# A change to a kernel

A Trainium2 kernel in Tile for eight cores. Each change is traced through the code before it is run; then its result is given, and at the end why.

## The inputs

From the reference program:

~~~python
D_MODEL = 2048
BATCH = 1
SEQ = 256
DEPTH = 1
PLE_DIM = 256
MIX_WIDTH = D_MODEL
HG_KEY = 128
HG_VAL = 128
HG_WIDTH = MIX_WIDTH // 2
HG_HEADS = HG_WIDTH // HG_KEY
ATT_HEAD_DIM = 128
ATT_WIDTH = MIX_WIDTH - HG_WIDTH
ATT_HEADS = ATT_WIDTH // ATT_HEAD_DIM
DILATED_BRANCHES = ((128, 1), (512, 4), (2048, 16))
ATT_BLOCK = 128
CHUNK = 64
D_FF = 5632
CONV_WIDTH = 3
EPS = 1e-6
IN_SIZES = (HG_WIDTH, HG_WIDTH, HG_WIDTH, HG_WIDTH, ATT_WIDTH, ATT_WIDTH, ATT_WIDTH)
IN_COLS = sum(IN_SIZES)
MEM_LEN = 256
HEAD_DIM = 128
N_CONV_GROUPS = 4
CONV_W = N_CONV_GROUPS * HEAD_DIM
CONV_K = 31
N_FOX_HEADS = 8
FOX_W = N_FOX_HEADS * HEAD_DIM
N_MEM_HEADS = 4
MEM_W = N_MEM_HEADS * HEAD_DIM
MIX_W = CONV_W + FOX_W + MEM_W
Q_BLOCK = 128
FORGET_BIAS_INIT = 2.0
D_IN = 3 * CONV_W + 4 * FOX_W + N_FOX_HEADS + 2 * MEM_W
_drawn_inputs = setup_float32
def setup_float32(seed=0):
    out = dict(first_inputs(seed))
    for name, value in second_inputs(seed + 1).items():
        if name != "x":
            out[name + "_2"] = value
    return out
def setup_float32(seed=0):
    import zlib
    import numpy as np
    out = dict(_drawn_inputs(seed))
    spreads = {}
    factors = {'conv_b': 3.489,
     'mem_2': 3.391,
     'norm_g_2': 4.972,
     'mem_norm_g_2': 8.0,
     'b_f_2': 64.0,
     'conv_b_2': 39.043,
     'conv_ln_g_2': 42.152,
     'conv_ln_b_2': 171.871,
     'w_mem_kv_2': 3.228}
    for name, (base, spread) in spreads.items():
        noise = np.random.default_rng([zlib.crc32(name.encode()), seed]).standard_normal(out[name].shape)
        drawn = base * np.exp(spread * noise) if base else spread * noise
        out[name] = __import__('jax').numpy.asarray(drawn.astype(out[name].dtype))
    for name, factor in factors.items():
        out[name] = (out[name] * factor).astype(out[name].dtype)
    return out
def setup_inputs():
    return {k: jnp.asarray(v).astype(jnp.bfloat16) for k, v in setup_float32(0).items()}
~~~

## The kernel

This version passes the check below. Parts that the changes do not touch are left out, as marked.

~~~python
import contextlib
import numpy as np
import ml_dtypes
import concourse.bass as bass
from concourse import mybir
F = mybir.ActivationFunctionType
ALU = mybir.AluOpType
AX = mybir.AxisListType
ET = mybir.EngineType
BF, F16, F32, U16 = mybir.dt.bfloat16, mybir.dt.float16, mybir.dt.float32, mybir.dt.uint16
EPS = 1e-6
NEG = -1e30
SCALE = 128 ** -0.5
def input_shard_spec():
    c = ("core_a", "core_b", "hbm")
    last2, last3 = (None, c), (None, None, c)
    return {
        "w_in": last3, "w_out": last3, "w_pg": last3, "w_pe": last3, "w_out_2": last3,
        "ln_mix_post": last2, "ln_ffn_post": last2,
        "norm_g_2": last2, "final_g_2": (c,), "mem_norm_g_2": last2,
        "mem_2": last3, "w_down": (None, c, None), "w_mem_kv_2": (None, c, None),
        "conv_w_2": last3, "conv_b_2": last2, "conv_ln_g_2": last2, "conv_ln_b_2": last2,
        "w_conv_pw_2": last3, "hgrn_norm": last2,
    }
# ... lines 25 to 44 left out
def kernel(tc, ins, outs):
    nc = tc.nc
    V, A, P, T, S = nc.vector, nc.scalar, nc.gpsimd, nc.tensor, nc.sync
    GROUP = [list(range(8))]
# ... lines 49 to 51 left out
    HV = [slice(0, 128), slice(128, 256)]
    SYNC = mybir.DependencyInfo(mybir.DependencyClass.Sync, mybir.DependencyReason.DATA)
    with tc.sbuf_pool(name="w", bufs=1) as wp, tc.sbuf_pool(name="wz", bufs=1) as wz, \
# ... lines 55 to 60 left out
        def sb(shape, dt=F16, tag=None, pool=None):
            pool = ap if pool is None else pool
            cnt[0] += 1
            nm = tag or f"t{cnt[0]}"
            return pool.tile(shape, dt, name=nm, tag=nm)
        def reuse(pool, size):
            at = [0]
            def make(shape, dt=F16):
                cnt[0] += 1
                n = int(np.prod(shape[1:])) * (4 if dt == F32 else 2)
                t = pool.tile(shape, dt, name=f"z{cnt[0]}", tag=f"z{cnt[0]}", offset=at[0])
                at[0] += (n + 31) // 32 * 32
                assert at[0] <= size, at
                return t
            return make
# ... lines 76 to 83 left out
        def reuse2(pool, start, size):
            at = [start]
            def make(shape, dt=F16):
                cnt[0] += 1
                n = int(np.prod(shape[1:])) * (4 if dt == F32 else 2)
                t = pool.tile(shape, dt, name=f"z{cnt[0]}", tag=f"z{cnt[0]}", offset=at[0])
                at[0] += (n + 31) // 32 * 32
                assert at[0] <= start + size, at
                return t
            return make
        def bank(dt=F32, n=512):
            return ps.tile([128, n], dt, name="b", tag="b")
        def load(out, in_, after=None):
            d = S.dma_start(out=out, in_=in_)
            if after is not None:
                tc.add_manual_dep(d.ins, after.ins.name, SYNC, reason="bulk load behind an exchange")
            return d
        def rows(src, n, pool=None, after=None):
            t = (pool or sb)([128, n], BF)
            load(t[:], src.rearrange("(o n) -> o n", o=1).to_broadcast([128, n]), after)
            return t
# ... lines 105 to 114 left out
        def pload(out, in_):
            pl.append((out, in_))
# ... lines 117 to 132 left out
        w_in = wz.tile([128, 16, 896], BF, name="w_in", tag="w_in", offset=0)
# ... lines 134 to 149 left out
        w_out = wo.tile([128, 16, 256], BF, name="w_out", tag="w_out", offset=0)
        wov = ins["w_out"][0].rearrange("(k p) c -> p k c", p=128)
        xo = db([128, 2, 256], BF)
        load(xo[:], ins["x"][0, :, ds(pid * 256, 256)].rearrange("(h p) c -> p h c", p=128))
        wpost = rows(ins["ln_mix_post"][0, :], 256, db)
        wfpre = rows(ins["ln_ffn_pre"][0, ds(pid * 256, 256)], 256, db)
        load(w_out[:, :8], wov[:, :8])
        w_pg = sb([128, 16, 256], BF, pool=wp)
        pgv = ins["w_pg"][0].rearrange("(k p) c -> p k c", p=128)
        def load_pg(k, after):
            load(w_pg[:, 4 * k:4 * k + 4], pgv[:, 4 * k:4 * k + 4], after)
# ... lines 161 to 165 left out
        ea_ = [sb([128, 2, 8, 128], tag=f"e1{j}") for j in range(2)]
        eat = [ea_[0][:, h] for h in range(2)]
        erc = [ea_[1][:, h] for h in range(2)]
        st1s = [db([128, 1], F32) for _ in range(2)]
        st1 = [db([128, 8], F32) for _ in range(2)]
# ... lines 171 to 180 left out
        MQ = db([128, 7, 256])
        MK = db([128, 7, 256])
# ... lines 183 to 185 left out
        def send(cc, i, dst, src, rearrange=None):
            kw = dict(rearrange=rearrange) if rearrange else dict(repeat="R p f -> S p R f")
            dst = dst.unsqueeze(2) if len(dst.shape) == 2 else dst
            inc = cc.remote_dma_broadcast_einops(dst, src, remote_sem=cc.sems[i], **kw)
            return cc.wait_inc(cc.sems[i], inc, acquire=[dst])
        def power(m, w=1):
            r = sb([128, w], F32)
            P.tensor_tensor(r[:], m, nhalf[:, :1].to_broadcast([128, w]), ALU.pow)
            return r
        def rstd(sums, n, w=1):
            m = sb([128, w], F32)
            V.tensor_scalar(m[:], sums, 1.0 / n, EPS, ALU.mult, ALU.add)
            return power(m[:], w)
        def rstd8(st, n=2048.0):
            m = sb([128, 1], F32)
            t = sb(list(st.shape), F32, tag=f"rs{len(st.shape)}")
            V.tensor_scalar(t[:], st, 1.0 / n, EPS, ALU.mult, ALU.add, accum_out=m[:])
            return power(m[:])
        def warm(n, o=None):
            o = bank()[:, :128] if o is None else o
            for i in range(n):
                T.matmul(o, wk[:], wk[:], start=True, stop=True)
        def spread(r):
            b = bank()
            T.matmul(b[:, :128], r[:, 0:1].to_broadcast([128, 128]), eye32[:], start=True, stop=True)
            t = sb([128, 128], F32)
            A.activation(t[:], b[:, :128], F.Copy)
            return t
# ... lines 214 to 222 left out
        if True:
# ... lines 224 to 238 left out
            def xtr(hh, j, b):
                for k in range(8):
                    T.transpose(b[:, k * 128:k * 128 + 128], xb[hh][:, (8 * j + k) * 128:(8 * j + k + 1) * 128], eyeb[:])
                xps[hh, j] = b
# ... lines 243 to 247 left out
            def evac(hh, j, a, e):
                V.tensor_tensor(xT[:, 8 * j + a:8 * j + e, HV[hh]], xps[hh, j][:, a * 128:e * 128].rearrange("p (k t) -> p k t", t=128),
                                lnm[:, 8 * j + a:8 * j + e].unsqueeze(2).to_broadcast([128, e - a, 128]), ALU.mult)
            def evac_a(hh, j):
                for k in range(8):
                    m = A.activation(xT[:, 8 * j + k, HV[hh]], xps[hh, j][:, k * 128:k * 128 + 128], F.Copy, scale=lnm[:, 8 * j + k:8 * j + k + 1])
                return m
# ... lines 255 to 258 left out
            def squares(j, last):
                for hh in range(2):
                    c = slice(j * 1024, j * 1024 + 1024)
                    q = A.activation(junk[:, c], xb[hh][:, c], F.Square, accum_out=ss[hh][:, j:j + 1])
                    tc.add_manual_dep(q.ins, last.ins.name, SYNC, reason="after the copies")
                return q
# ... lines 265 to 272 left out
            KS = 12
            def in_mm(u, k):
                T.matmul(acc[u][:, :256], w_in[:, k, u * 128:u * 128 + 128], xT[:, k], start=k == 0, stop=k == 15)
# ... lines 276 to 312 left out
            def seg(s):
                return a2r[:, ds((pid + 8 * s) // 7, 1), :].rearrange("p o t -> p (o t)")
            w_up = wu.tile([128, 16, 1024], BF, name="w_up", tag="w_up", offset=0)
            w_up2 = wu.tile([128, 16, 384], BF, name="w_up2", tag="w_up2", offset=32768)
            uv = ins["w_up"][0].rearrange("(k p) c -> p k c", p=128)
            UC = [(0, 384), (384, 704), (704, 1024), (1024, 1408)]
            def load_up(i, k, after):
                a, e = UC[i]
                o = a if a < 704 else a + 5632 - 704
                dst = w_up[:, 4 * k:4 * k + 4, a:e] if i < 3 else w_up2[:, 4 * k:4 * k + 4]
                return load(dst, uv[:, 4 * k:4 * k + 4, ds(pid * 704 + o, e - a)], after)
            load(w_out[:, 8:], wov[:, 8:], lastu)
            for k in range(4):
                load_up(0, k, lastu)
            for k in range(2):
                load_up(1, k, lastu)
            w_pe = sb([128, 2, 256], BF, pool=wp)
            pb = sb([128, 2, 256], BF)
            mks = fb0([128, 2, 8, 194])
            for m in range(2):
                for n in range(2):
                    b = bank()
                    for a in range(2):
                        T.matmul(b[:], memT[:, a, m * 128:m * 128 + 128], wkv[:, a, n * 512:n * 512 + 512], start=a == 0, stop=a == 1)
                    if n == 0:
                        V.tensor_copy(mks[:, m, :, :128].rearrange("p (h e) c -> p h e c", e=2),
                                      b[:].rearrange("p (h o c) -> p h o c", h=4, o=1).to_broadcast([128, 4, 2, 128]))
                    else:
                        A.activation(mks[:, m, :, 128:192], b[:].rearrange("p (d c) -> p d c", d=8), F.Copy)
                V.tensor_scalar(mks[:, m, :, 192:194], msq[:, m:m + 1].unsqueeze(2).to_broadcast([128, 8, 2]), 1.0 / 2048, 0.0, ALU.mult, ALU.add)
            order.__exit__(None, None, None)
            order = tc.manual_schedule()
            order.__enter__()
            th = zb([128, 2, 256], F32)
            Qb = zb([128, 9, 256])
            Kb = zb([128, 8, 256])
            fx = zb([128, 256])
            A.activation(th[:, 0], seg(1), F.Tanh, scale=0.5)
            A.activation(th[:, 1], seg(0), F.Tanh, scale=0.5)
            tm = zb([128, 2, 3, 128])
            tmb = []
            for hh in range(2):
                b = bank(F16, 1024)
                for j, s in enumerate((2, 3, 6)):
                    T.transpose(b[:, j * 128:j * 128 + 128], seg(s)[:, HV[hh]], eye16)
                tmb.append(b)
            aqs = zb([128, 256])
            V.tensor_scalar(aqs[:], seg(4), SCALE, None, ALU.mult)
            sc = []
            for hh in range(2):
                nk = 128 * (hh + 1)
                b = bank()
                base = 0 if hh == 0 else 256
                T.matmul(b[:, :nk], eyeb[:], kbf[:, base:base + nk], start=True, stop=False)
                T.matmul(b[:, :nk], eyeb[:], kbf[:, base + nk:base + 2 * nk], start=False, stop=False)
                T.matmul(b[:, :nk], aqs[:, HV[hh]], seg(5)[:, :nk], start=False, stop=True)
                sc.append(b)
            V.tensor_scalar(fx[:], th[:, 0], 0.5, 0.5, ALU.mult, ALU.add)
            V.tensor_scalar(Kb[:, 0], th[:, 0], -0.25, 0.25, ALU.mult, ALU.add)
            Tl = [fx]
            def level(l):
                nb = 128 >> l
                Tv = Tl[-1][:].rearrange("p (b e) -> p b e", e=2)
                H = 1 << l
                if l < 6:
                    Tn = zb([128, nb])
                    V.tensor_tensor(Tn[:], Tv[:, :, 0], Tv[:, :, 1], ALU.mult)
                    Tl.append(Tn)
                def side(t, e):
                    return t.rearrange("p (b e h) -> p b e h", e=2, h=H)[:, :, e]
                A.activation(side(MQ[:, l], 1), Tv[:, :, 0:1].to_broadcast([128, nb, H]), F.Copy)
                A.activation(side(MK[:, l], 0), Tv[:, :, 1:2].to_broadcast([128, nb, H]), F.Copy)
            def qstep(l):
                V.tensor_tensor(Qb[:, l + 2], Qb[:, l + 1], MQ[:, l], ALU.mult)
            def kstep(l, eng):
                eng.tensor_tensor(Kb[:, l + 1], Kb[:, l], MK[:, l], ALU.mult)
            level(0)
            V.scalar_tensor_tensor(Qb[:, 0], th[:, 1], 1.0, seg(0), ALU.add, ALU.mult)
            level(1)
            V.tensor_tensor(Qb[:, 1], Qb[:, 0], fx[:], ALU.mult)
            mxs, prs, dens = [], [], []
            def sm_max(hh):
                mx = sb([128, 1], F32)
                V.tensor_reduce(mx[:], sc[hh][:, :128 * (hh + 1)], AX.X, ALU.max, negate=True)
                mxs.append(mx)
            for l in range(2):
                kstep(l, P)
            qstep(0)
            level(2)
            kstep(2, P)
            qstep(1)
            level(3)
            sm_max(0)
            qstep(2)
            level(4)
            sm_max(1)
            qstep(3)
            level(5)
            qstep(4)
            level(6)
            kstep(3, V)
            qstep(5)
            kstep(4, V)
            qstep(6)
            kstep(5, V)
            kstep(6, V)
            V.tensor_scalar(hgn[:], hgn[:], 0.5, None, ALU.mult)
            for hh in range(2):
                A.activation(tm[:, hh], tmb[hh][:, :384].rearrange("p (j c) -> p j c", j=3), F.Copy)
            for hh in range(2):
                nk = 128 * (hh + 1)
                pr = zb([128, nk])
                den = sb([128, 1], F32)
                A.activation(pr[:], sc[hh][:, :nk], F.Exp, bias=mxs[hh][:], accum_out=den[:])
                prs.append(pr)
                dens.append(den)
            gw = zb([128, 2, 128], F32)
            tg = zb([128, 2, 128], F32)
            A.activation(tg[:], tm[:, :, 1], F.Tanh, scale=0.5)
            gh = zb([128, 2, 128], F32)
            def sm_norm(hh):
                V.reciprocal(dens[hh][:], dens[hh][:])
                P.tensor_scalar(prs[hh][:], prs[hh][:], dens[hh][:], None, ALU.mult)
            sms = [zb([128, 7, 128]) for _ in range(2)]
            def rec_scores(hh):
                o = 128 * hh
                b = bank()
                for j in range(4):
                    T.matmul(b[:, j * 128:j * 128 + 128], Kb[:, max(j - 1, 0), HV[hh]], Qb[:, j, HV[hh]], start=True, stop=True)
                b0 = b
                b = bank()
                for j in range(2):
                    T.matmul(b[:, j * 128:j * 128 + 128], Kb[:, 3 + j, HV[hh]], Qb[:, 4 + j, HV[hh]], start=True, stop=True)
                T.matmul(b[:, 256:384], wm[:, :128], eyeb[:], start=True, stop=False)
                for i in range(2):
                    T.matmul(b[64 * i:64 * i + 32, 288 + 64 * i:320 + 64 * i], Kb[:, 5, o + 64 * i:o + 64 * i + 32],
                             Qb[:, 6, o + 64 * i + 32:o + 64 * i + 64], start=False, stop=False)
                T.matmul(b[:64, 320:384], Kb[:, 6, o:o + 64], Qb[:, 7, o + 64:o + 128], start=False, stop=False)
                T.matmul(b[:, 256:384], wm[:, :128], eyeb[:], start=False, stop=True)
                V.tensor_tensor(sms[hh][:, :4], b0[:].rearrange("p (j t) -> p j t", j=4), k16[:, :512].rearrange("p (j t) -> p j t", j=4), ALU.mult)
                A.activation(sms[hh][:, 6], b[:, 256:384], F.Copy)
                V.tensor_tensor(sms[hh][:, 4:6], b[:, :256].rearrange("p (j t) -> p j t", j=2), k16[:, 512:768].rearrange("p (j t) -> p j t", j=2), ALU.mult)
            def rec_out(hh):
                b = bank()
                for j in range(7):
                    T.matmul(b[:, :128], sms[hh][:, j], tm[:, hh, 0], start=j == 0, stop=hh == 0 and j == 6)
                if hh == 1:
                    T.matmul(b[:, :128], sx[:], tm[:, 0, 0], start=False, stop=True)
                ss = sb([128, 1], F32)
                A.activation(junk2[:, :128], b[:, :128], F.Square, accum_out=ss[:])
                return b, rstd(ss[:], 128.0)
            def rec_norm(hh, br):
                b, r = br
                oh = zb([128, 128])
                V.scalar_tensor_tensor(oh[:], b[:, :128], r[:], gw[:, hh], ALU.mult, ALU.mult)
                return oh
            def rec_send(hh, oh):
                warm(5, wb[hh][:, 256:384])
                b = bank(F16, 1024)
                T.transpose(b[:, :128], oh[:], eye16)
                V.tensor_copy(erc_s[hh][:], b[:, :128])
                send(cc, 3 + hh, erc[hh], erc_s[hh][:])
            def att_T(hh):
                nk = 128 * (hh + 1)
                b = bank(F16, 1024)
                for j in range(hh + 1):
                    T.transpose(b[:, j * 128:j * 128 + 128], prs[hh][:, j * 128:j * 128 + 128], eye16)
                pT2 = zb([128, nk])
                A.activation(pT2[:], b[:, :nk], F.Copy)
                return pT2
            def att_out(hh, pT2):
                b = bank()
                if hh == 0:
                    warm(6, b[:, 384:])
                for j in range(hh + 1):
                    T.matmul(b[:, :128], tm[:, j, 2], pT2[:, j * 128:j * 128 + 128], start=j == 0, stop=j == hh)
                A.activation(eat_s[hh][:], b[:, :128], F.Copy)
                send(cc, 1 + hh, eat[hh], eat_s[hh][:])
            for m in range(2):
                send(cc, 11 + m, mkr[:, m], mks[:, m], "R P S F -> S P R F")
            P.tensor_tensor(gh[:], tm[:, :, 1], hgn[:].unsqueeze(1).to_broadcast([128, 2, 128]), ALU.mult)
            rec_scores(0)
            sm_norm(0)
            sm_norm(1)
            rec_scores(1)
            b = bank()
            T.matmul(b[:, :128], Kb[:, 7, :128], Qb[:, 8, 128:], start=True, stop=True)
            sx = zb([128, 128])
            A.activation(sx[:], b[:, :128], F.Copy)
            V.scalar_tensor_tensor(gw[:], tg[:], 1.0, gh[:], ALU.add, ALU.mult)
            ro0 = rec_out(0)
            oh0 = rec_norm(0, ro0)
            pT0 = att_T(0)
            ro1 = rec_out(1)
            pT1 = att_T(1)
            att_out(0, pT0)
            att_out(1, pT1)
            oh1 = rec_norm(1, ro1)
            mw = zb([128, 2, 256], F32)
            wb = [bank() for _ in range(2)]
            def mix(hh, j):
                for c in range(8):
                    marks["m", hh, j] = T.matmul(wb[hh][:, :256], (erc, eat)[j][hh][:, c], w_out[:, 8 * j + c], start=j == 1 and c == 0, stop=j == 0 and c == 7)
            marks = {}
            zb2 = reuse(wz, 28672)
            mwp = zb2([128, 256], F32)
            hr = [zb2([128, 256]) for _ in range(2)]
            def st1_send(hh):
                A.activation(junk2[:, :256], wb[hh][:, :256], F.Square, accum_out=st1s[hh][:])
                send(cc, 5 + hh, st1[hh][:], st1s[hh][:])
                if hh == 0:
                    V.tensor_tensor(mwp[:], wb[0][:, :256], wpp[:], ALU.mult)
                else:
                    V.tensor_tensor(mw[:, hh], wb[hh][:, :256], wpost[:], ALU.mult)
            def st2_send(hh):
                ev = A.activation(junk2[:, :256], hr[hh][:], F.Square, accum_out=st2s[hh][:])
                send(cc, 9 + hh, st2[hh][:], st2s[hh][:])
                return ev
            def tsend(cc, i, hw, dst, src):
                b = bank(F16, 1024)
                for a in range(2):
                    T.transpose(b[:, a * 128:a * 128 + 128], hw[:, a * 128:a * 128 + 128], eye16)
                c = V.tensor_copy(src, b[:, :256])
                send(cc, i, dst, src)
                return c
            rec_send(0, oh0)
            rec_send(1, oh1)
            warm(5, wb[0][:, 256:384])
            mix(0, 1)
            for p_ in pl:
                load(*p_, marks["m", 0, 1])
            mix(1, 1)
            warm(4)
            mix(0, 0)
            st1_send(0)
            mix(1, 0)
            kvb = bank()
            def kv_gather(m):
                for r_ in range(8):
                    T.matmul(kvb[:, 256 * m:256 * m + 194], eye16, mkr[:, m, r_], start=r_ == 0, stop=r_ == 7)
            kv_gather(0)
            warm(4)
            r = rstd8(st1[0][:])
            hw0 = zb2([128, 256])
            V.scalar_tensor_tensor(hw0[:], mwp[:], r[:], xw[:], ALU.mult, ALU.add)
            st1_send(1)
            r1 = rstd8(st1[1][:])
            tsend(cc, 7, hw0, e2[0][:], e2s[0][:])
            kv_gather(1)
            V.scalar_tensor_tensor(hr[1][:], mw[:, 1], r1[:], xo[:, 1], ALU.mult, ALU.add)
            ev = tsend(cc, 8, hr[1], e2[1][:], e2s[1][:])
            warm(7)
            for k in range(2, 4):
                load_up(1, k, ev)
            for k in range(4):
                load_up(2, k, ev)
            V.tensor_tensor(mw[:, 0], wb[0][:, :256], wpost[:], ALU.mult)
            V.scalar_tensor_tensor(hr[0][:], mw[:, 0], r[:], xo[:, 0], ALU.mult, ALU.add)
            st2_send(0)
            ev = st2_send(1)
            for k in range(4):
                load_up(3, k, ev)
            load(pb[:], ins["p"][0, 0].rearrange("(h p) c -> p h c", p=128), ev)
            load(w_pe[:], ins["w_pe"][0].rearrange("(k p) c -> p k c", p=128), ev)
            peT = sb([128, 2, 2, 128])
            mvp = sb([128, 2, 128])
            mkT = sb([128, 256])
            cpar = sb([128, 64], F32)
            def late_mem():
                b = bank(BF, 1024)
                for hh in range(2):
                    for a in range(2):
                        T.transpose(b[:, a * 256 + hh * 128:a * 256 + hh * 128 + 128], pb[:, hh, a * 128:a * 128 + 128], eyeb[:])
                V.tensor_copy(pT[:], b[:, :512].rearrange("p (a m) -> p a m", a=2))
                P.memset(mvp[:], 0.0)
                kv = kvb[:].rearrange("p (m c) -> p m c", m=2)
                mrm = rstd(kv[:, :, 192:193].rearrange("p m o -> p (m o)"), 1.0, 2)
                for m in range(2):
                    V.tensor_scalar(mkn[:, m], kv[:, m, :128], mrm[:, m:m + 1], None, ALU.mult)
                    V.tensor_scalar(mvp[:, m, 64:], kv[:, m, 128:192], mrm[:, m:m + 1], None, ALU.mult)
            def embed():
                b = bank()
                for c in range(2):
                    for a in range(2):
                        T.matmul(b[:, c * 256:c * 256 + 256], w_pe[:, a, c * 128:c * 128 + 128], pT[:, a], start=a == 0, stop=a == 1)
                A.activation(peT[:].rearrange("p h c t -> p c h t"), b[:].rearrange("p (c h t) -> p c h t", c=2, h=2), F.Copy, scale=0.5)
            e2x = ob0([128, 8, 256])
            pT = ob0([128, 2, 256], BF)
            mkn = ob0([128, 2, 128])
            e2v = e2[1][:].rearrange("p r (a t) -> p (r a) t", a=2)
            def weigh2(j, eng):
                eng.tensor_tensor(e2x[:].rearrange("p r (a t) -> p (r a) t", a=2)[:, 4 * j:4 * j + 4], e2v[:, 4 * j:4 * j + 4],
                                  lnm[:, 16 + 4 * j:20 + 4 * j].unsqueeze(2).to_broadcast([128, 4, 128]), ALU.mult)
        w_dn = wd.tile([128, 6, 2048], BF, name="w_dn", tag="w_dn", offset=0)
        w_pw = sb([64, 8, 64], BF, pool=wp)
        w_o2 = sb([128, 8, 2, 256], BF, pool=wp)
        up = fb([128, 11, 258])
        act = [fb([128, 6, 128]) for _ in range(2)]
        cv = fb([128, 11, 128])
        gls = [fb([128, 6, 128]), ob0([128, 6, 128])]
        rss = [sb([128, 8, 256], tag=f"X{h}", pool=ap0) for h in range(2)]
        rs = [sb([128, 8, 256], tag=f"e1{h}") for h in range(2)]
        if True:
            P.memset(up[:, :, :2], 0.0)
            def cp(j, i):
                if i == 5:
                    o = 30 + j if j < 3 else 43
                elif j < 3:
                    o = (5 * j + i) if i < 5 else 15 + 5 * j + i - 6
                else:
                    o = 33 + i if i < 5 else 38 + i - 6
                return cpar[:, o:o + 1]
            R2 = [None, None]
            rr2 = [None, None]
            GRP = ((0, 1, 2, 3), (4, 5, 6, 7), (8, 9, 10))
            def up_mm(hh, gi):
                g = GRP[gi]
                b = bank()
                for j, i in enumerate(g):
                    for k in range(16):
                        lhs = w_up[:, k, i * 128:i * 128 + 128] if i < 8 else w_up2[:, k, i * 128 - 1024:i * 128 - 896]
                        mm = T.matmul(b[:, j * 128:j * 128 + 128], lhs,
                                      (e2[0], e2x)[hh][:, k // 2, (k % 2) * 128:(k % 2) * 128 + 128], start=k == 0, stop=k == 15)
                        if k == 0:
                            marks[hh, i] = mm
                    if i == 2 + (hh == 0):
                        R2[hh] = spread(rr2[hh] if hh else rstd8(st2[0][:]))
                return b
            def up_conv(hh, gi, b):
                g = GRP[gi]
                n = len(g)
                gl = gls[hh]
                V.tensor_tensor(up[:, g[0]:g[0] + n, 2 + hh * 128:130 + hh * 128], b[:, :n * 128].rearrange("p (j t) -> p j t", j=n),
                                R2[hh][:].unsqueeze(1).to_broadcast([128, n, 128]), ALU.mult)
                if hh == 0:
                    if gi == 0:
                        rr2[1] = rstd8(st2[1][:])
                    for j in ((0, 1), (2, 3), ())[gi]:
                        weigh2(j, P)
                for i in g:
                    u = up[:, i, hh * 128:hh * 128 + 130]
                    A.activation(cv[:, i], u[:, 2:], F.Identity, bias=cp(3, i), scale=cp(2, i))
                    V.scalar_tensor_tensor(cv[:, i], u[:, 1:129], cp(1, i), cv[:, i], ALU.mult, ALU.add)
                    V.scalar_tensor_tensor(cv[:, i], u[:, :128], cp(0, i), cv[:, i], ALU.mult, ALU.add)
                if gi == 0:
                    gelu(gl[64:, 0:4], cv[:64, 0:4])
                    gelu(gl[:64, 1:5], cv[64:, 0:4])
                elif gi == 1:
                    gelu(gl[64:, 4:6], cv[:64, 4:6])
                    gelu(gl[:64, 5], cv[64:, 4])
            def gelu(o, i):
                A.activation(o, i, F.Gelu_apprx_tanh)
            def up_act(hh, gi):
                a = act[hh]
                gl = gls[hh]
                if gi == 1:
                    V.tensor_tensor(a[64:, 0], gl[64:, 0], cv[64:, 5], ALU.mult)
                    V.tensor_tensor(a[:, 1:3], gl[:, 1:3], cv[:, 6:8], ALU.mult)
                elif gi == 2:
                    V.tensor_tensor(a[:, 3:6], gl[:, 3:6], cv[:, 8:11], ALU.mult)
            def ffn_up(hh, gi):
                up_conv(hh, gi, up_mm(hh, gi))
                up_act(hh, gi)
            db_ = [[None] * 4 for _ in range(2)]
            def ffn_down(hh, n, ks):
                if ks[0] == 0:
                    db_[hh][n] = bank()
                b = db_[hh][n]
                for k in ks:
                    kk = slice(0 if k else 64, 128)
                    mm = T.matmul(b[:], act[hh][kk, k], w_dn[kk, k, n * 512:n * 512 + 512], start=k == 0, stop=k == 5)
                    marks["d", hh, n, k] = mm
            def down_copy(hh, n):
                d = rss[hh][:, 2 * n:2 * n + 2].rearrange("p d c -> p (d c)")
                if hh == 1 and n == 3:
                    A.activation(d[:, :256], db_[hh][n][:, :256], F.Copy)
                    V.tensor_copy(d[:, 256:], db_[hh][n][:, 256:])
                elif n % 2:
                    V.tensor_copy(d, db_[hh][n][:])
                else:
                    A.activation(d, db_[hh][n][:], F.Copy)
            bu = up_mm(0, 0)
            b_ = bank(BF, 1024)
            T.transpose(b_[:, :64], prm[:], eyeb[:64, :64])
            V.tensor_copy(cpar[:], b_[:, :64])
            up_conv(0, 0, bu)
            up_act(0, 0)
            c1.__exit__(None, None, None)
            ffn_up(0, 1)
            ffn_up(1, 0)
            late_mem()
            ffn_up(0, 2)
            hT0 = sb([128, 256])
            b = bank(F16, 1024)
            for a in range(2):
                T.transpose(b[:, a * 128:a * 128 + 128], hr[0][:, a * 128:a * 128 + 128], eye16)
            A.activation(hT0[:], b[:, :256], F.Copy)
            dv = ins["w_down"][0, 64:, :].rearrange("(k p) c -> p k c", p=128)
            gl_ = [(0, 4), (0, 5), (0, 6), (0, 7), (1, 0), (1, 1)]
            load(w_dn[64:, 0], ins["w_down"][0, :64, :], marks[gl_[0]])
            for k in range(5):
                load(w_dn[:, 1 + k], dv[:, k], marks[gl_[1 + k]])
            load_pg(0, marks[1, 2])
            load_pg(1, marks[1, 2])
            load_pg(2, marks[1, 3])
            load_pg(3, marks[0, 8])
            Dg = sb([128, 16, 64])
            eyeh = sb([128, 64])
            P.tensor_scalar(eyeh[:64], eyep[:64, 128:192], 0.5, None, ALU.mult)
            P.tensor_scalar(eyeh[64:], eyep[64:, 192:256], 0.5, None, ALU.mult)
            for m in range(16):
                P.tensor_scalar(Dg[:, m], eyeh[:], cpar[:, 44 + m:45 + m], None, ALU.mult)
            ffn_up(1, 1)
            embed()
            b = bank(F16, 1024)
            for m in range(2):
                T.transpose(b[:, m * 128:m * 128 + 128], mkn[:, m], eye16)
            V.tensor_copy(mkT[:], b[:, :256])
            w2 = wz.tile([128, 7, 16, 128], BF, name="w2", tag="w2", offset=0)
            i2 = ins["w_in_2"][0].rearrange("(k p) c -> p k c", p=128)
            def w2l(i, c, *m):
                for a in range(2):
                    load(w2[:, i, 8 * a:8 * a + 8], i2[:, 8 * a:8 * a + 8, ds(c, 128)], m[a])
            load(w2[:, 0, :, :64], i2[:, :, ds(pid * 64, 64)], marks[1, 1])
            load(w2[:, 0, :, 64:], i2[:, :, ds(pid * 64 + 512, 64)], marks[1, 2])
            wfl = sb([128, 2, 8], BF)
            load(wfl[:], ins["w_in_2"][0, ds(pid * 256, 256), 4608:4616].rearrange("(k p) c -> p k c", p=128), marks[1, 3])
            bfo = sb([128, 1], BF)
            load(bfo[:], ins["b_f_2"][:, ds(pid, 1)].to_broadcast([128, 1]), marks[1, 3])
            w2l(2, pid * 128 + 2560, marks[1, 4], marks[1, 6])
            cvb = rows(ins["conv_b_2"][0, :], 64, None, marks[1, 7])
            lng = rows(ins["conv_ln_g_2"][0, :], 64, None, marks[1, 7])
            lnb = rows(ins["conv_ln_b_2"][0, :], 64, None, marks[1, 7])
            fing = rows(ins["final_g_2"][:], 256, None, marks[1, 7])
            load(w_pw[:], ins["w_conv_pw_2"][0].rearrange("(k p) c -> p k c", p=64), marks[1, 7])
            e4 = [sb([128, 8, 256], tag="e20"), ub([128, 8, 256])]
            e5 = [ub([128, 8, 256]) for h in range(2)]
            efx = [ub([128, 8, 128]) for h in range(2)]
            ecm = [ub([128, 8, 128]) for h in range(2)]
            e7 = ub([128, 2, 8, 258], U16)
            e7b = ub([128, 8, 132], U16)
            e7bs = sb([128, 132], U16)
            stc = [ub([128, 8, 2], F32) for _ in range(2)]
            ecx = sb([128, 2, 8, 194], tag="mkr")
            ec = [ecx[:64, h, :, :128] for h in range(2)]
            st3 = [ub([128, 8], F32) for _ in range(2)]
            st5 = [ub([128, 8, 9], F32) for _ in range(2)]
            st3s = [sb([128, 1], F32) for _ in range(2)]
            st5s = [sb([128, 9], F32) for _ in range(2)]
            stcs = [sb([128, 2], F32) for _ in range(2)]
            e4s = [sb([128, 256]) for _ in range(2)]
            e5s = [sb([128, 256]) for _ in range(2)]
            ecs = [sb([64, 128]) for _ in range(2)]
            fxs = [sb([128, 128]) for _ in range(2)]
            cms = [sb([128, 128]) for _ in range(2)]
            e7s = [sb([128, 258], U16) for _ in range(2)]
            c2 = tc.collective(replica_groups=GROUP, sems=23, stream="second",
                               shared_outs=[t[:] for t in e4 + e5 + efx + ecm + stc + st3 + st5 + rs] + [e7[:], e7b[:], ecx[:]])
            cc = c2.__enter__()
            for n in range(4):
                ffn_down(0, n, range(6))
                down_copy(0, n)
            send(cc, 20, rs[0][:], rss[0][:], "R P S F -> S P R F")
            ub2 = reuse2(wu, 32768, 12288)
            w2l(1, pid * 128 + 1536, marks["d", 0, 0, 0], marks["d", 0, 1, 0])
            bu = up_mm(1, 2)
            w2l(4, (pid // 2) * 128 + 5640, marks[1, 9], marks[1, 10])
            up_conv(1, 2, bu)
            def reduce_T(hh):
                b = bank()
                for a in range(2):
                    for r in range(8):
                        T.matmul(b[:, a * 128:a * 128 + 128], rs[hh][:, r, a * 128:a * 128 + 128], eye16, start=r == 0, stop=r == 7)
                return b
            sq = [sb([128, 256], BF) for _ in range(2)]
            yw = [sb([128, 256]), e4s[1]]
            h2T = [e4s[0]]
            hT = [hT0, e2s[1]]
            hb = [ub2([128, 256], F32) for _ in range(2)]
            h3T = [sb([128, 2, 128]) for _ in range(2)]
            R4, r4 = [None, None], [None, None]
            col = lambda a: slice(a * 128, a * 128 + 128)
            def weigh(hh, b):
                marks["w", hh] = V.tensor_tensor(yw[hh][:].rearrange("p (a t) -> p a t", a=2), b[:, :256].rearrange("p (a t) -> p a t", a=2),
                                                 cpar[:, 60:62].unsqueeze(2).to_broadcast([128, 2, 128]), ALU.mult)
            def sq_y(hh, b):
                A.activation(sq[hh][:], b[:, :256], F.Square)
            def y_stats(hh):
                b = bank()
                for a in range(2):
                    marks["s", hh] = T.matmul(b[:, :1], sq[hh][:, col(a)], oneb[:], start=a == 0, stop=a == 1)
                A.activation(st3s[hh][:], b[:, :1], F.Copy)
                send(cc, hh, st3[hh][:], st3s[hh][:])
            def spread3(hh):
                R4[hh] = spread(r4[hh])
            def two(t):
                return t.rearrange("p (a t) -> p a t", a=2)
            def scaled(eng, o, i, hh):
                eng.tensor_tensor(two(o), two(i), R4[hh][:].unsqueeze(1).to_broadcast([128, 2, 128]), ALU.mult)
            hp1 = ub2([128, 256], F32)
            def resid0():
                spread3(0)
                t = sb([128, 256], F32, tag="r2t")
                scaled(V, t[:], yw[0][:], 0)
                V.tensor_tensor(h2T[0][:], t[:], hT[0][:], ALU.add)
            def resid0b():
                V.tensor_tensor(hb[0][:], h2T[0][:], peT[:, 0].rearrange("p c t -> p (c t)"), ALU.add)
            def resid1b():
                scaled(P, hb[1][:], yw[1][:], 1)
                P.tensor_tensor(hb[1][:], hb[1][:], hp1[:], ALU.add)
            def gate_mm(src, b=None, cols=(0, 1), mid=None):
                if b is None:
                    b = bank()
                for a in cols:
                    for k in range(16):
                        if a == 1 and k == 8 and mid is not None:
                            mid()
                        marks["g", a] = T.matmul(b[:, col(a)], w_pg[:, k, col(a)], src[:, k // 2, (k % 2) * 128:(k % 2) * 128 + 128], start=k == 0, stop=k == 15)
                return b
            sga = [[ub2([128, 128], F32) for _ in range(2)] for _ in range(2)]
            def gate_out(hh):
                t = sb([128, 256], F32, tag="sgt")
                for a in range(2):
                    V.tensor_tensor(t[:, col(a)], sga[hh][a][:], peT[:, hh, a], ALU.mult)
                h3 = h3T[hh][:].rearrange("p a t -> p (a t)")
                V.tensor_tensor(h3, t[:], hb[hh][:], ALU.add)
                for a in range(2):
                    V.tensor_scalar(e5s[hh][:, col(a)], h3T[hh][:, a], cpar[:, 62 + a:63 + a], None, ALU.mult)
                A.activation(sq[hh][:], h3, F.Square)
                send(cc, 4 + hh, e5[hh][:], e5s[hh][:])
            def logits(hh):
                b = bank()
                for a in range(2):
                    T.matmul(b[:, 1:9], e5s[hh][:, col(a)], wfl[:, a], start=a == 0, stop=a == 1)
                for a in range(2):
                    T.matmul(b[:, 0:1], sq[hh][:, col(a)], oneb[:], start=a == 0, stop=a == 1)
                A.activation(st5s[hh][:], b[:, :9], F.Copy)
            def logits_send(hh):
                send(cc, 6 + hh, st5[hh][:], st5s[hh][:])
            R3, r3 = [None, None], [None, None]
            def scales(hh):
                r3[hh] = rstd8(st5[hh][:, :, 0])
            y0 = reduce_T(0)
            sq_y(0, y0)
            ffn_down(1, 0, range(3))
            ffn_down(1, 1, range(3))
            y_stats(0)
            up_act(1, 2)
            weigh(0, y0)
            load(w2[:, 3, :8], i2[:, :8, ds(pid * 128 + 3584, 128)], marks["s", 0])
            junk1 = sb([128, 1])
            A.activation(junk1[:], eyeh[:, :1], F.Exp)
            r4[0] = rstd8(st3[0][:])
            for n in range(2, 4):
                ffn_down(1, n, range(3))
            ffn_down(1, 0, range(3, 5))
            P.tensor_tensor(hp1[:], e2s[1][:], peT[:, 1].rearrange("p c t -> p (c t)"), ALU.add)
            resid0()
            ffn_down(1, 0, range(5, 6))
            down_copy(1, 0)
            send(cc, 2, e4[0][:], e4s[0][:])
            for n in range(1, 4):
                ffn_down(1, n, range(3, 6))
                down_copy(1, n)
            send(cc, 21, rs[1][:], rss[1][:], "R P S F -> S P R F")
            tri, one = qb([128, 128], BF), qb([128, 128], BF)
            tri_d = nc.inline_tensor(tri_c, name="tri_c")
            load(tri[:], tri_d[:, :128], marks["d", 1, 3, 5])
            load(one[:], tri_d[:, 128:], marks["d", 1, 3, 5])
            load(w2[:, 3, 8:], i2[:, 8:, ds(pid * 128 + 3584, 128)], marks["d", 1, 3, 5])
# ... lines 883 to 925 left out
            def e5k(hh, k):
                return e5[hh][:, k // 2, (k % 2) * 128:(k % 2) * 128 + 128]
            def proj(hh, i):
                b = bank()
                for k in range(16):
                    mm = T.matmul(b[:, :128], w2[:, i, k], e5k(hh, k), start=k == 0, stop=k == 15)
                marks["p", hh, i] = mm
                return b
            def silu2(dst, x2, eng, tag):
                t = sb(list(x2.shape), F32, tag=f"silu{tag}")
                A.activation(t[:], x2, F.Tanh)
                if eng is P:
                    P.tensor_tensor(t[:], t[:], x2, ALU.mult)
                    P.tensor_tensor(dst, t[:], x2, ALU.add)
                    return
                eng.scalar_tensor_tensor(dst, t[:], 1.0, x2, ALU.add, ALU.mult)
            def conv_in(hh, b):
                t0 = qb([128, 128])
                V.tensor_tensor(t0[:], b[:, :128], R3[hh][:], ALU.mult)
                sgb = qb([64, 128], F32)
                A.activation(sgb[:], t0[64:, :], F.Tanh, scale=0.5)
                V.scalar_tensor_tensor(U2[:64, 30 + hh * 128:158 + hh * 128], sgb[:], 1.0, t0[:64, :], ALU.add, ALU.mult)
                V.scalar_tensor_tensor(U2[64:, 29 + hh * 128:157 + hh * 128], sgb[:], 1.0, t0[:64, :], ALU.add, ALU.mult)
            def conv(hh):
                b = bank()
                for m in range(16):
                    kk = 128 if m < 15 else 64
                    T.matmul(b[:, :64], U2[:kk, hh * 128 + 2 * m:hh * 128 + 2 * m + 128], Dg[:kk, m], start=m == 0, stop=m == 15)
                V.scalar_tensor_tensor(cvy[hh][:], b[:, :64], 1.0, cvb[:], ALU.mult, ALU.add, accum_out=stcs[hh][:, 0:1])
                A.activation(junk2[:, :64], cvy[hh][:], F.Square, accum_out=stcs[hh][:, 1:2])
                send(cc, 8 + hh, stc[hh][:], stcs[hh][:])
            nm = [sb([128, 1], F32) for _ in range(2)]
            rc = [None, None]
            def conv_norm_a(hh):
                s2 = sb([128, 2], F32)
                V.tensor_reduce(s2[:], stc[hh][:].rearrange("p r s -> p s r"), AX.X, ALU.add)
                V.tensor_scalar(nm[hh][:], s2[:, 0:1], -1.0 / 512, None, ALU.mult)
                vr = sb([128, 1], F32)
                V.scalar_tensor_tensor(vr[:], s2[:, 0:1], nm[hh][:], s2[:, 1:2], ALU.mult, ALU.add)
                V.tensor_scalar(vr[:], vr[:], 512 * EPS, 512 * EPS, ALU.add, ALU.max)
                rc[hh] = power(vr[:])
            def conv_norm_b(hh):
                P.tensor_scalar(cvy[hh][:], cvy[hh][:], nm[hh][:], rc[hh][:], ALU.add, ALU.mult)
                P.tensor_tensor(cvy[hh][:], cvy[hh][:], lnw[:], ALU.mult)
                P.tensor_tensor(cvy[hh][:], cvy[hh][:], lnb[:], ALU.add)
            def conv_silu(hh):
                cvs = sb([128, 64], tag=f"cvs{hh}")
                silu2(cvs[:], cvy[hh][:], V, "c")
                return cvs
            def conv_send(hh, cvs):
                b = bank(F16, 1024)
                T.transpose(b[:64, :128], cvs[:], eye16)
                A.activation(ecs[hh][:], b[:64, :128], F.Copy)
                send(cc, 10 + hh, ec[hh][:], ecs[hh][:])
            def sm1(b, nk, tag):
                mx = sb([128, 1], F32, tag=f"mx{tag}")
                V.tensor_reduce(mx[:], b[:, :nk], AX.X, ALU.max, negate=True)
                p_ = sb([128, nk], tag=f"p{tag}")
                den = sb([128, 1], F32, tag=f"dn{tag}")
                A.activation(p_[:], b[:, :nk], F.Exp, bias=mx[:], accum_out=den[:])
                return p_, den
            def sm2(pd, eng=None):
                p_, den = pd
                V.reciprocal(den[:], den[:])
                (eng or V).tensor_scalar(p_[:], p_[:], den[:], None, ALU.mult)
            def ptrans(p_, nk, tag):
                b2 = bank(F16, 1024)
                for j in range(nk // 128):
                    T.transpose(b2[:, j * 128:j * 128 + 128], p_[:, j * 128:j * 128 + 128], eye16)
                pt = sb([128, nk], tag=f"pt{tag}")
                A.activation(pt[:], b2[:, :nk], F.Copy)
                return pt
            def ev_q(hh, b):
                V.scalar_tensor_tensor(fqT[hh][:], b[:, :128], SCALE, R3[hh][:], ALU.mult, ALU.mult)
            def ev_k(hh, b):
                V.tensor_tensor(fkT[:, HV[hh]], b[:, :128], R3[hh][:], ALU.mult)
            def fox_v(hh):
                b = bank()
                for k in range(16):
                    T.matmul(b[:, :128], e5k(hh, k), w2[:, 3, k], start=k == 0, stop=k == 15)
                A.activation(fvt[:, hh], b[:, :128], F.Copy, scale=r3[hh][:])
            def mem_q(hh):
                b = proj(hh, 4)
                V.scalar_tensor_tensor(mqT[hh][:], b[:, :128], SCALE, R3[hh][:], ALU.mult, ALU.mult)
            def gates(hh, i, dst):
                b = proj(hh, i)
                gt = qb([128, 128], F32)
                V.scalar_tensor_tensor(gt[:], b[:, :128], 0.5, R3[hh][:], ALU.mult, ALU.mult)
                silu2(dst[hh][:], gt[:], V, hh)
            def mem_scores(hh):
                b = bank()
                T.matmul(b[:, :256], mqT[hh][:], mkT[:], start=True, stop=True)
                return sm1(b, 256, f"m{hh}")
            def forget(hh):
                t = sb([128, 1], F32)
                V.tensor_reduce(t[:], st5[hh][:, :, ds(pid + 1, 1)].rearrange("p r o -> p (r o)"), AX.X, ALU.add)
                V.scalar_tensor_tensor(zz[:, hh:hh + 1], t[:], r3[hh][:], bfo[:], ALU.mult, ALU.add)
            def forget_log():
                A.activation(nlf[:], zz[:], F.Softplus, scale=-1.0)
                A.activation(junk1[:], zz[:, :1], F.Exp, scale=0.0)
            nls = [sb([128, 2], BF) for _ in range(3)]
            def forget_parts():
                r_ = nlf
                for i in range(3):
                    P.tensor_copy(nls[i][:], r_[:])
                    if i < 2:
                        d = sb([128, 2], F32, tag=f"nd{i}")
                        P.tensor_tensor(d[:], r_[:], nls[i][:], ALU.subtract)
                        r_ = d
            def fox_scores(hh):
                b = bank()
                def add(o, h, m, stop):
                    for i in range(3):
                        T.matmul(o, nls[i][:, h:h + 1].to_broadcast([128, 128]), m, start=False, stop=stop and i == 2)
                o = b[:, hh * 128:hh * 128 + 128]
                T.matmul(o, eyeb[:], kbf[:, 768:896], start=True, stop=False)
# ... lines 1042 to 1049 left out
            def fox_out(hh, pt):
                b = bank()
                for j in range(hh + 1):
                    T.matmul(b[:, :128], fvt[:, j], pt[:, j * 128:j * 128 + 128], start=j == 0, stop=j == hh)
                V.tensor_tensor(fxs[hh][:], b[:, :128], fgs[hh][:], ALU.mult)
                send(cc, 12 + hh, efx[hh][:], fxs[hh][:])
            def mem_out(hh, pt):
                b = bank()
                for j in range(2):
                    T.matmul(b[:, :128], mvp[:, j], pt[:, j * 128:j * 128 + 128], start=j == 0, stop=j == 1)
                V.tensor_tensor(cms[hh][64:], b[64:, :128], gts[hh][64:], ALU.mult)
            def conv_out(hh):
                b = bank()
                for c in range(8):
                    T.matmul(b[:64, :128], w_pw[:, c], ec[hh][:, c], start=c == 0, stop=c == 7)
                V.tensor_tensor(cms[hh][:64], b[:64, :128], gts[hh][:64], ALU.mult)
                send(cc, 14 + hh, ecm[hh][:], cms[hh][:])
            ob_ = [None, None]
            def out_mm(hh, j, first):
                if first:
                    ob_[hh] = bank()
                    for a in range(2):
                        T.matmul(ob_[hh][:, :256], h3T[hh][:, a], eyep[:, 128 - a * 128:384 - a * 128], start=a == 0, stop=False)
                for c in range(8):
                    T.matmul(ob_[hh][:, :256], (efx, ecm)[j][hh][:, c], w_o2[:, c, j], start=False, stop=not first and c == 7)
            def out_send(hh):
                V.tensor_tensor(e7s[0][:, :256].bitcast(F16), ob_[0][:, :256], fing[:], ALU.mult)
                A.activation(junk2[:, :256], ob_[0][:, :256], F.Square, accum_out=e7s[0][:, 256:258].bitcast(F32))
                send(cc, 16, e7[:, 0], e7s[0][:])
            def out_cols(a, j):
                b = obc[a]
                if j == 1:
                    for k in range(2):
                        T.matmul(b[:, :128], h3T[1][:, k], eyep[:, 128 + (a - k) * 128:256 + (a - k) * 128], start=k == 0, stop=False)
                for c in range(8):
                    T.matmul(b[:, :128], (efx, ecm)[j][1][:, c], w_o2[:, c, j, col(a)], start=False, stop=j == 0 and c == 7)
            def out_part(a):
                b, d = obc[a], (e7s[1], e7bs)[a]
                A.activation(junk2[:, col(a)], b[:, :128], F.Square, accum_out=e7bs[:, 128 + 2 * a:130 + 2 * a].bitcast(F32))
                V.tensor_tensor(d[:, :128].bitcast(F16), b[:, :128], fing[:, col(a)], ALU.mult)
                send(cc, (17, 22)[a], (e7[:, 1, :, :128], e7b[:])[a], (e7s[1][:, :128], e7bs[:])[a])
            ob = [sb([128, 2048], BF, tag=f"X{h}", pool=ap0) for h in range(2)]
            def final(hh):
                if hh:
                    r = rstd8(e7b[:, :, 128:132].bitcast(F32))
                else:
                    r = rstd8(e7[:, 0, :, 256:258].bitcast(F32).rearrange("p r o -> p (r o)"))
                for j in range(2):
                    o = ob[hh][:, j * 1024:j * 1024 + 1024].rearrange("p (r c) -> p r c", r=4)
                    i = e7[:, hh, 4 * j:4 * j + 4, :256].bitcast(F16)
                    if hh:
# ... lines 1101 to 1104 left out
                        V.tensor_scalar(o[:, :c, 128:], i2_[:, :c], r[:], None, ALU.mult)
                    else:
                        V.tensor_scalar(o[:, :2 + j], i[:, :2 + j], r[:], None, ALU.mult)
                        A.activation(o[:, 2 + j:], i[:, 2 + j:], F.Copy, scale=r[:])
# ... lines 1109 to 1188 left out
~~~

## The check

Each version is built for the chip and then run in the instruction-level simulator with its race detector on. The run must end, and the outputs must be finite and agree with the reference within bounds. A version can fail by a data race, a semaphore race, a deadlock, NaN or inf, wrong values, a read of memory that it has not written, or a refusal by the build. The simulator fills memory that was never written with NaN and refuses most reads of bytes that still belong to an earlier tile. Tile gives a tile its slot at its first write; tiles of one tag take their slots in the order in which the code first writes them, while other ready work may be reordered; a deadlock over slots is found when the kernel is built. The race detector takes semaphore waits and drains, with what follows from them, as order. Queue order serves between TensorE's matmuls and transposes, except in the row-tile case below; on another engine it does not order a compute instruction's write after an earlier compute instruction's read, whatever the distance. It also counts as data races, when nothing orders them, two engines on one PSUM bank and 32-partition quadrant, reads included; two matmuls from different row tiles of one tiling mode into one bank and quadrant; and two Pool instructions in which different Q7 cores both read or both write the same 16 partitions, the cores being counted from each operand's start partition. A wait on an engine's compute instruction covers its earlier compute instructions. Most reads of SBUF or PSUM bytes last written under another tensor's name are refused, padding included.

## Change 1, to the kernel above

~~~diff
--- before.py
+++ after.py
@@ -512,7 +512,7 @@
             wb = [bank() for _ in range(2)]
             def mix(hh, j):
                 for c in range(8):
-                    marks["m", hh, j] = T.matmul(wb[hh][:, :256], (erc, eat)[j][hh][:, c], w_out[:, 8 * j + c], start=j == 1 and c == 0, stop=j == 0 and c == 7)
+                    marks["m", hh, j, c] = marks["m", hh, j] = T.matmul(wb[hh][:, :256], (erc, eat)[j][hh][:, c], w_out[:, 8 * j + c], start=j == 1 and c == 0, stop=j == 0 and c == 7)
             marks = {}
             zb2 = reuse(wz, 28672)
             mwp = zb2([128, 256], F32)
@@ -539,6 +539,7 @@
             rec_send(1, oh1)
             warm(5, wb[0][:, 256:384])
             mix(0, 1)
+            load_up(1, 2, marks["m", 0, 1, 0])
             for p_ in pl:
                 load(*p_, marks["m", 0, 1])
             mix(1, 1)
@@ -562,8 +563,7 @@
             V.scalar_tensor_tensor(hr[1][:], mw[:, 1], r1[:], xo[:, 1], ALU.mult, ALU.add)
             ev = tsend(cc, 8, hr[1], e2[1][:], e2s[1][:])
             warm(7)
-            for k in range(2, 4):
-                load_up(1, k, ev)
+            load_up(1, 3, ev)
             for k in range(4):
                 load_up(2, k, ev)
             V.tensor_tensor(mw[:, 0], wb[0][:, :256], wpost[:], ALU.mult)
@@ -698,8 +698,8 @@
             up_conv(0, 0, bu)
             up_act(0, 0)
             c1.__exit__(None, None, None)
+            ffn_up(1, 0)
             ffn_up(0, 1)
-            ffn_up(1, 0)
             late_mem()
             ffn_up(0, 2)
             hT0 = sb([128, 256])
~~~

### Trace

1. The hunks in order.
 - `mix`: the matmul handle is stored under a second key, `marks["m", hh, j, c]`; no instruction changes.
 - After `mix(0, 1)`: a new `load_up(1, 2, marks["m", 0, 1, 0])`, a sync-queue DMA into `w_up[:, 8:12, 384:704]`.
 - After `warm(7)`: the loop over k = 2, 3 becomes `load_up(1, 3, ev)`.
 - Call order: `ffn_up(1, 0)` moves ahead of `ffn_up(0, 1)`. It touches `up`, `cv`, `gls`, `e2x`, `R2`, `rr2`, and banks of tag "b".

2. The key. `marks = {}` stands after `def mix` but before the first call `mix(0, 1)`. On that call c = 0 sets `("m", 0, 1, 0)` and c = 7 leaves `("m", 0, 1)` on the last matmul, so the `pl` loads keep their handle. Other four-part keys begin with "d". The name exists when used; closed.

3. The early load. `load_up(1, 2, ...)` has a = 384, e = 704, o = 384, so `dst = w_up[:, 8:12, 384:704]`, from columns `pid * 704 + 384` on, 320 wide. Is anything else live in those bytes? `load_up(0, k, lastu)` for k = 0..3 writes columns 0:384 of all sixteen rows, and `load_up(1, 0..1, lastu)` writes columns 384:704 of rows 0..7. The piece is disjoint from both and lies under the same tile name. Earlier tenants of pool `wu` stand in left-out lines. Readers are `w_up[:, k, i * 128:...]` for i = 3..5, in later matmuls, which Tile makes wait on the load. Pieces k = 0, 1, 2, 3 are all still loaded once. Nothing printed goes against it.

4. The moved call, scales first. `ffn_up(1, 0)` runs `up_mm(1, 0)` over i = 0..3. At i == 2 it runs `spread(rr2[hh])`, and `rr2[1] = rstd8(...)` is set in `up_conv(0, 0)`, under `hh == 0` and `gi == 0`. That call still precedes, so the scale exists.

5. The moving operand: are all sixteen slices of `e2x` written by now? The matmul reads `(e2[0], e2x)[hh][:, k // 2, (k % 2) * 128:(k % 2) * 128 + 128]`. For hh = 1, k = 0 is `e2x[:, 0, 0:128]`, k = 7 is `e2x[:, 3, 128:256]`, k = 8 is `e2x[:, 4, 0:128]`, k = 15 is `e2x[:, 7, 128:256]`.
 The only printed writer is `weigh2(j, eng)`, which views `e2x` as "p (r a) t" and writes slices `4 * j:4 * j + 4`. So j = 0 gives 0..3, j = 1 gives 4..7, j = 2 gives 8..11, j = 3 gives 12..15.
 The caller is `for j in ((0, 1), (2, 3), ())[gi]: weigh2(j, P)`, under `hh == 0`. With gi = 0, only j = 0 and 1 are issued; j = 2 and 3 wait for gi = 1, inside `up_conv(0, 1)`.

6. The two orders. Before the change: `up_conv(0, 0)` writes slices 0..7, `ffn_up(0, 1)` writes 8..15, then `up_mm(1, 0)` reads 0..15. After: `up_conv(0, 0)` writes 0..7, `up_mm(1, 0)` reads 0..15, and only then does `ffn_up(0, 1)` write 8..15. At k = 8 the tensor engine reads `e2x[:, 4, 0:128]` before its write is even issued. Dependencies follow the order in which the code issues accesses, so Tile treats the later `weigh2(2)` as a write after that read and makes it wait for the read. No schedule repairs this.

7. What stands in those bytes? `e2x = ob0([128, 8, 256])` is a fresh name. The definition of `ob0` is left out, so the bytes are either untouched, hence NaN, or left by a tile of another name, whose read is refused. Both are reads of bytes not written under `e2x`. A deadlock does not follow: the tile has its slot from `weigh2(0)`, and the read waits on nothing that comes later.

8. The rest of the moved block. `up_conv(1, 0)` reads `up[:, i, 128:258]` for i = 0..3; columns 128:130 come from `up_conv(0, 0)`, 130:258 from itself. It overwrites `cv[:, 0:4]` after the half-0 gelus read them, and `up_act(0, 1)` needs only `cv[64:, 5]` and `cv[:, 6:8]`, written in `up_conv(0, 1)`. Halves of `gls` are separate tiles. The `marks[1, 0]` to `marks[1, 3]` entries exist before the `w_dn` and `w2` loads use them; firing earlier than `marks[0, 4]` does no harm, since both precede the loads. No second fault.

9. Weighing. The early weight load and the key look sound on the printed lines. The moved call consumes half of `e2x` before it is produced, certain on every schedule and on every core. The first event should be the k = 8 matmul of `up_mm(1, 0)` reading unwritten or foreign bytes; NaN in an output would only be its consequence.

Verdict before the run: it reads memory that it has not written, or goes out of bounds (chance of passing: 2 in 100).

### Result

The version read memory that it had not written, or went out of bounds.

~~~text
concourse.bass_interp.WorkerFailure: Worker process crashed during simulation: 1 (exit code 1), 2 (exit code 1), 3 (exit code 1), 4 (exit code 1), 5 (exit code 1), 6 (exit code 1), 7 (exit code 1), 8 (exit code 1)
Worker 1 raised RuntimeError: Attempt to read data for sbuf tensor z116_840 (id: 125) accessed memory that's potentially conflicting with
- w_out_161 (line 150, id: 18)
(The other workers' errors are in this exception's `raised`, and on stderr.)
~~~

## Trying a fix

Steps 5 to 7 found this fault. Likely `z116_840` is `e2x`, made by `ob0`, and `w_out` (line 150, id 18) the earlier tile still owning its unwritten slices 8..15, read by `up_mm(1, 0)` from k = 8. The repair issues all four `weigh2` calls at gi = 0, keeping the moved call.

~~~diff
--- before.py
+++ after.py
@@ -648,5 +648,5 @@
                     if gi == 0:
                         rr2[1] = rstd8(st2[1][:])
-                    for j in ((0, 1), (2, 3), ())[gi]:
+                    for j in ((0, 1, 2, 3), (), ())[gi]:
                         weigh2(j, P)
                 for i in g:
~~~

All sixteen slices of `e2x` are now written in `up_conv(0, 0)`, before `up_mm(1, 0)` reads them; the source `e2[1]` is already read there by `weigh2(0)`. No tile or byte is added, and `rr2[1]` is still computed ahead of the weighing. What remains is a fault that the crash hid, in the early load into `w_up` or the new order of banks and of `cv`. The printed lines show none, so the risk is small. Chance of passing: 90 in 100.

The patched version passed the check.

The run confirms that writing all sixteen slices of `e2x` ahead of the moved call closes the fault; the patched version was not run on a chip. That `z116_840` is `e2x` rested on the left-out `ob0`, and the try said "Likely". The patch cures the fault and keeps every hunk of the change. It gives up only the later issue of `weigh2(2)` and `weigh2(3)`. Just ahead of `ffn_up(1, 0)` would be another place (not run).

## Why change 1 failed

The rule that decides the case comes from the check's text: most reads of bytes last written under another tensor's name are refused, and this matmul's read of `e2x` is one of them. In the passing kernel, calling `ffn_up(0, 1)` first protected the read, because its `up_conv` issued the last two `weigh2` calls.

By the code a chip would be harmed too (not run): the matmuls would multiply stale weight bytes, and `weigh2(2)` and `weigh2(3)` come later in program order.

The trace in hindsight. The forecast was right, and steps 5 and 6 decided it. Recounted, k = 8 gives `e2x[:, 4, 0:128]`, which agrees. Step 7 left open whether the bytes were untouched or foreign, because `ob0` is left out; the message settles it as foreign. Step 3 rested on left-out lines for earlier tenants of pool `wu`; the patched version leaves the early load alone and met no fault there in the simulator.

To carry over. When a call that consumes a whole buffer is moved ahead of another call, list which helper inside the passed-over call writes which slices of that buffer, including writes hidden under a condition such as `hh == 0`.
